# Transformer block: RWKV and sparse attention branches, gated merge, convolutional feed-forward

A Trainium2 kernel in Tile, and a series of changes to it. Each change is traced through the code, then its result is given.

The kernel normalises and transposes `x` into a high part `hh` and a low part `hl`, then projects them with weight tiles that `wload` fetches, `wsplit` splits into `whi` and `wlo`, and `wnext` hands out first in, first out. The RWKV branch runs over four head pairs and eight chunks of 64 tokens, and generators such as `fill` slip other projections between its dependent steps. The attention branch builds compressed keys and values in `compress`, and a gated merge, an output projection and a convolutional feed-forward follow. PSUM is eight banks: four of tag `mm`, two of `a` and two of `b`. Semaphores come from tracked reads and writes of each tile, and inside `tc.manual_schedule` blocks the tensor engine keeps the order of the code.

## The inputs

The reference program's inputs, by name, type and shape:

~~~text
x: float32 [1, 512, 1024]
attn_norm_g: float32 [1, 1024]
w_in: float32 [1, 1024, 5144]
rel_bias: float32 [32, 8]
q_norm_g: float32 [1, 64]
k_norm_g: float32 [1, 64]
cmp_pe_k: float32 [1, 32, 64]
cmp_w1_k: float32 [1, 2048, 256]
cmp_w2_k: float32 [1, 256, 64]
cmp_pe_v: float32 [1, 32, 64]
cmp_w1_v: float32 [1, 2048, 256]
cmp_w2_v: float32 [1, 256, 64]
rwkv_mu: float32 [1, 1792]
rwkv_w0: float32 [1, 512]
rwkv_w2: float32 [1, 64, 512]
rwkv_a0: float32 [1, 512]
rwkv_a2: float32 [1, 64, 512]
rwkv_g2: float32 [1, 128, 512]
rwkv_k_k: float32 [1, 512]
rwkv_k_a: float32 [1, 512]
rwkv_r_k: float32 [1, 8, 64]
rwkv_ln_g: float32 [1, 512]
rwkv_ln_b: float32 [1, 512]
w_proj_a: float32 [1, 512, 1024]
w_proj_b: float32 [1, 512, 1024]
w_out: float32 [1, 1024, 1024]
ffn_norm_g: float32 [1, 1024]
w_up: float32 [1, 1024, 5632]
conv_w: float32 [1, 3, 5632]
conv_b: float32 [1, 5632]
w_down: float32 [1, 2816, 1024]
~~~

## The kernel

This version passes the check below. Parts that the changes do not touch are left out, as marked.

~~~python
import math
from contextlib import ExitStack
import numpy as np
import concourse.bass as bass
import concourse.tile as tile
from concourse import mybir
from concourse._compat import with_exitstack
F32 = mybir.dt.float32
F32R = mybir.dt.float32r
I32 = mybir.dt.int32
AF = mybir.ActivationFunctionType
ALU = mybir.AluOpType
AX = mybir.AxisListType
PSUM = bass.MemoryType.PSUM
DRAM = bass.MemoryType.DRAM
S = 512
D = 1024
NT = S // 128
KT = D // 128
DH = 64
H = 8
NH2 = H // 2
C = 64
NCH = S // C
DFF = 2816
NF = DFF // 128
NCMP = 31
NEG = -1e30
NGA = 1
NGB = 7
DECAY = math.exp(-0.5)
O_Q, O_KC, O_VC, O_KS, O_VS, O_KW, O_VW, O_GATE, O_RWKV, O_GA, O_GB = (
    0, 512, 640, 768, 896, 1024, 1152, 1280, 1304, 3096, 4120)
W_SW = O_RWKV - O_KS
ROWS = {}
# ... lines 36 to 41 left out
NROWS = _n
NR0 = ROWS["ffn_norm_g"][0]
DBG = {}
def consts_array():
    p = np.arange(128)
    q = np.arange(128)
    ident = np.eye(128)
    s, t = p[:, None] % C, q[None, :] % C
    mask = np.where(q[None, :] < C, s < t, s <= t)
    ones = (p[:, None] // DH) == (q[None, :] // DH)
    cmask = p[:, None] >= np.arange(32)[None, :] * 16 + 31
    return np.concatenate([ident, mask, ones, cmask], axis=1).astype(np.float32)
def onehot_array():
    def bucket(n):
        m = np.maximum(n, 1).astype(np.float32)
        ratio = np.log(m / np.float32(16)) / np.float32(math.log(8.0))
        large = np.minimum(16 + (ratio * np.float32(16)).astype(np.int32), 31)
        return np.where(n < 16, n, large)
    dist = 255 - np.arange(384)
    oh = np.zeros((33, dist.size), np.float32)
    ok = dist >= 0
    oh[bucket(np.maximum(dist, 0)), np.arange(dist.size)] = ok
    oh[32] = ~ok
    return oh
@with_exitstack
def hybrid_block(ctx: ExitStack, tc: tile.TileContext, A: dict, out: bass.AP):
    nc = tc.nc
    v, sc, te = nc.vector, nc.scalar, nc.tensor
    def dbg(name, ap):
        if name in DBG:
            nc.sync.dma_start(DBG[name], ap)
    x_in = A["x"][0]
    w_in = A["w_in"][0]
    cp = ctx.enter_context(tc.tile_pool(name="const", bufs=1))
    ps = ctx.enter_context(tc.tile_pool(name="psum", bufs=1, space=PSUM))
    hp = ctx.enter_context(tc.tile_pool(name="hT", bufs=1))
    dp = ctx.enter_context(tc.tile_pool(name="dram", bufs=1, space=DRAM))
    wp = ctx.enter_context(tc.tile_pool(name="w", bufs=1))
    def pool(name, side="left"):
        cm = tc.tile_pool(name=name, bufs=1, side=side)
        return cm, cm.__enter__()
    def close(cm):
        cm.__exit__(None, None, None)
    def bank(tag, bufs, shape=(128, 512)):
        return ps.tile(list(shape), F32, name="ps_" + tag, tag=tag, bufs=bufs)
    def mmb():
        return bank("mm", 4)
    def pa():
        return bank("a", 2)
    def pb():
        return bank("b", 2)
    def mm(o, l, r, start, stop):
        te.matmul(o, lhsT=l, rhs=r, start=start, stop=stop)
    def act(o, i, f=AF.Copy, **kw):
        sc.activation(o, i, f, **kw)
    def tt(o, a, b, op):
        v.tensor_tensor(o, a, b, op=op)
    def ts(o, a, s1, s2, op0=ALU.mult, op1=ALU.add):
        if s2 is None:
            v.tensor_scalar(o, a, s1, None, op0=op0)
        else:
            v.tensor_scalar(o, a, s1, s2, op0=op0, op1=op1)
    def stt(o, a, s, b, op0=ALU.mult, op1=ALU.add):
        v.scalar_tensor_tensor(o, a, s, b, op0=op0, op1=op1)
    kc = cp.tile([128, 416], F32, name="kc")
    ident, mask, ones, cmask = kc[:, 0:128], kc[:, 128:256], kc[:, 256:384], kc[:, 384:416]
    prm = cp.tile([128, NROWS], F32, name="prm")
    cw = cp.tile([128, 4, 2 * NF], F32, name="cw")
    xp_cm, xp = pool("x")
    xt = xp.tile([128, NT, D], F32, name="xt")
    one = xp.tile([128, 1], F32, name="one")
    v.memset(one, 1.0)
    act(one, one, AF.Tanh)
    pr0 = xp.tile([8, 128], F32, name="pr0")
    for t in range(NT):
        nc.sync.dma_start(xt[:, t], x_in[128 * t:128 * t + 128])
    sc.dma_start(kc, A["consts"])
    sc.dma_start(pr0, A["attn_norm_g"][0].rearrange("(r p) -> r p", p=128))
    pra = xp.tile([NR0, 128], F32, name="pra")
    for name in ("rwkv_mu", "rwkv_w0", "rwkv_a0", "rwkv_k_k", "rwkv_k_a", "rwkv_r_k", "rwkv_ln_g", "rwkv_ln_b"):
        r0, n = ROWS[name]
        src = A[name]
        if name == "rwkv_r_k":
            src = src.rearrange("l h d -> l (h d)")
        nc.gpsimd.dma_start(pra[r0:r0 + n], src[0].rearrange("(r p) -> r p", p=128))
    ang = cp.tile([128, 8], F32, name="ang")
    pt = pa()
    te.transpose(pt[:, 0:8], pr0, ident[0:8, 0:8])
    v.tensor_copy(ang, pt[:, 0:8])
    def col(name, i=0):
        r0, n = ROWS[name]
        return prm[:, r0 + i:r0 + i + 1]
    def cols(name):
        r0, n = ROWS[name]
        return prm[:, r0:r0 + n]
    def rstd(ap, n, eps=1e-6, tag=""):
        p, w = ap.shape
        m, y = (cp.tile([128, 32], F32, name=k, tag=k + tag, bufs=2)[0:p, 0:w] for k in ("rs_m", "rs_y"))
        ts(m, ap, 1.0 / n, eps)
        ts(ap.bitcast(I32), m.bitcast(I32), -0.5, float(0x5f3759df))
        for i in range(3):
            tt(y, ap, ap, ALU.mult)
            stt(y, y, -0.5, m, ALU.mult, ALU.mult)
            stt(ap, y, 1.5, ap, ALU.add, ALU.mult)
    def square_sums(ss, h, xt, t, hf):
        cs = slice(512 * hf, 512 * hf + 512)
        act(h[:, cs], xt[:, t, cs], AF.Square, accum_out=ss[:, t, hf:hf + 1])
    def transposes(gcols, hh, hl, hs):
        for k in range(KT):
            pt = mmb() if k < 4 else pa() if k < 6 else pb()
            for t in range(NT):
                te.transpose(pt[:, 128 * t:128 * t + 128], hs[t][:, 128 * k:128 * k + 128], ident)
            act(hh[:, k], pt, AF.Copy, scale=gcols[:, k:k + 1])
            stt(hl[:, k], pt, gcols[:, k:k + 1], hh[:, k].bitcast(F32), ALU.mult, ALU.subtract)
    def pair_transposes(gcols, hh, hl, hs, pair):
        cs = slice(256 * pair, 256 * pair + 256)
        for k2 in range(KT // 2):
            pt = pa() if k2 < 2 else pb()
            for k in (2 * k2, 2 * k2 + 1):
                for i in range(2):
                    o = 256 * (k % 2) + 128 * i
                    te.transpose(pt[:, o:o + 128], hs[2 * pair + i][:, 128 * k:128 * k + 128], ident)
            for k in (2 * k2, 2 * k2 + 1):
                src = pt[:, 256 * (k % 2):256 * (k % 2) + 256]
                act(hh[:, k, cs], src, AF.Copy, scale=gcols[:, k:k + 1])
                stt(hl[:, k, cs], src, gcols[:, k:k + 1], hh[:, k, cs].bitcast(F32), ALU.mult, ALU.subtract)
    def norm_tiles(pool_):
        return (cp.tile([128, NT, 2], F32, name="ss", tag="ss"),
                [pool_.tile([128, D], F32, name="h", tag="h", bufs=NT) for _ in range(NT)])
    hh = hp.tile([128, KT, S], F32R, name="hh", tag="hh")
    hl = hp.tile([128, KT, S], F32R, name="hl", tag="hl")
    _, hs = norm_tiles(xp)
    ssx = xp.tile([128, NT], F32, name="ssx")
    for t in range(NT):
        act(hs[t], xt[:, t], AF.Square, accum_out=ssx[:, t:t + 1])
    for t in (0, 2):
        rstd(ssx[:, t:t + 2], D)
        ts(hs[t], xt[:, t], ssx[:, t:t + 1], None)
        if t:
            act(hs[t + 1], xt[:, t + 1], AF.Copy, scale=ssx[:, t + 1:t + 2])
        else:
            ts(hs[t + 1], xt[:, t + 1], ssx[:, t + 1:t + 2], None)
    transposes(ang, hh, hl, hs)
    pt = mmb()
    te.transpose(pt[:, 0:NR0], pra, ident[0:NR0, 0:NR0])
    v.tensor_copy(prm[:, 0:NR0], pt[:, 0:NR0])
    omm = cp.tile([128, 14], F32, name="omm")
    ts(omm, cols("rwkv_mu"), -1.0, 1.0)
    w0h = cp.tile([128, 4], F32, name="w0h")
    ts(w0h, cols("rwkv_w0"), 0.5, None)
    kah = cp.tile([128, 4], F32, name="kah")
    ts(kah, cols("rwkv_k_a"), 0.5, None)
    a0h = cp.tile([128, 4], F32, name="a0h")
    ts(a0h, cols("rwkv_a0"), 0.5, None)
    oma = cp.tile([128, 4], F32, name="oma")
    ts(oma, cols("rwkv_k_a"), -0.5, 1.0)
    dbg("hh", hh.bitcast(F32))
    dbg("hl", hl.bitcast(F32))
    def weight_tiles():
        def cols(w, o, kt=KT, eng=v):
            return w[:, o:o + 128], kt, 128, eng
        def rows(w, o, n, kt=KT, eng=v):
            step = 1024 // n
            for i, k0 in enumerate(range(0, kt, step)):
                kn = min(step, kt - k0)
                yield w[128 * k0:128 * (k0 + kn), o:o + n], kn, n, eng[i] if type(eng) is list else eng
        pool_ = nc.gpsimd
        yield cols(w_in, O_RWKV + 1536, eng=pool_)
        yield cols(w_in, O_RWKV + 1664, eng=pool_)
        for p in range(NH2):
            for o in (512, 0, 1024):
                yield cols(w_in, O_RWKV + o + 128 * p)
        yield cols(w_in, O_KC)
        yield from rows(w_in, O_Q, 512, eng=[v, pool_, ("spare", pool_), v])
        yield cols(w_in, O_VC)
        yield from rows(w_in, O_KS, 256, eng=[v, ("spare", v)])
        for m in range(NGA):
            yield cols(w_in, O_GA + 128 * m)
        yield from rows(w_in, O_KW, 280, eng=pool_)
        for m in range(NGA, KT):
            if m < 4:
                for s4 in range(m if m > NGA else 0, m + 1):
                    for s_ in "kv":
                        yield A["cmp_w1_" + s_][0][512 * s4:512 * s4 + 512], 4, 256, None
            yield cols(w_in, O_GA + 128 * m)
        for m in range(NGB):
            yield cols(w_in, O_GB + 128 * m)
        for m in range(KT):
            if m + NGB < KT:
                yield cols(w_in, O_GB + 128 * (m + NGB), eng=pool_ if m else v)
            yield cols(A["w_proj_b"][0], 128 * m, NH2, eng=pool_)
        for m in range(KT):
            yield cols(A["w_proj_a"][0], 128 * m, NH2)
        yield from rows(A["w_out"][0], 0, 512)
        yield from rows(A["w_out"][0], 512, 512, eng=())
        for f in range(NF):
            yield cols(A["w_up"][0], DFF + 128 * f)
            yield cols(A["w_up"][0], 128 * f)
        for hf in range(2):
            yield from rows(A["w_down"][0], 512 * hf, 512, NF)
    wtiles = weight_tiles()
    loads, ahead = [], []
    late = [hs[NT - 1][:, 0:1]]
    def wload():
        nxt = next(wtiles, None)
        if nxt is not None:
            src, kt, n, eng = nxt
            raw = wp.tile([128, kt, n], F32, name="raw", tag="raw", bufs=3)
            nc.sync.dma_start(raw, src.rearrange("(k p) n -> p k n", p=128))
            loads.append((raw, kt, n, eng))
    def wsplit():
        if loads:
            raw, kt, n, eng = loads.pop(0)
            if eng is None:
                ahead.append(raw)
                return
            if type(eng) is tuple:
                eng = eng[1]
                hi, lo = (spare[:, i].rearrange("p (k n) -> p k n", n=n) for i in range(2))
                act(hi, raw)
            else:
                hi = wp.tile([128, kt, n], F32R, name="whi", tag="whi", bufs=2)
                act(hi, raw)
                lo = wp.tile([128, kt, n], F32R, name="wlo", tag="wlo", bufs=2)
            if late:
                nc.gpsimd.tensor_copy(lo[:, 0, 0:1], late.pop())
            eng.tensor_tensor(lo, raw, hi.bitcast(F32), op=ALU.subtract)
            ahead.append((hi, lo))
    def wnext(kt, n):
        wload()
        if loads and loads[0][3] != ():
            wsplit()
        w = ahead.pop(0)
        assert list((w if type(w) is not tuple else w[0]).shape) == [128, kt, n]
        return w
    wload()
    wload()
    wsplit()
    close(xp_cm)
    def run(g):
        while True:
            try:
                next(g)
            except StopIteration as e:
                return e.value
    def dense_fm_g(xh, xl, kt=KT):
        hi, lo = wnext(kt, 128)
        p = mmb()
        for k in range(kt):
            mm(p, hi[:, k], xh[:, k], k == 0, False)
            mm(p, hi[:, k], xl[:, k], False, False)
            if 4 * k == 3 * kt - 4:
                yield
        for k in range(kt):
            mm(p, lo[:, k], xh[:, k], False, k == kt - 1)
        return p
    def dense_fm(xh, xl, kt=KT):
        return run(dense_fm_g(xh, xl, kt))
    gp_cm, gp = pool("tb", "right")
# ... lines 301 to 304 left out
    AR = mp.tile([128, NH2, NCH, 2, C], F32, name="AR", tag="AR")
    AB = abp.tile([128, NCH, NH2, 2, 128], F32, name="AB")
    BKT = rp.tile([128, NCH, NH2, 2, DH], F32, name="BKT")
    UV = rp.tile([128, NCH, NH2, 2, DH], F32, name="UV")
    BO = gp.tile([128, 4, S], F32, name="BO", tag="BO")
    PC = rp.tile([128, NH2, NCH], F32, name="PC")
    sg = gp.tile([128, S], F32, name="sg", tag="sg")
    g2 = gp.tile([128, 512], F32, name="g2", tag="g2")
    scanm = tp.tile([128, NCH, C], F32, name="scanm")
    v.memset(scanm, 1.0)
    v.memset(scanm[:, :, 0:1], 0.0)
    wa = tp.tile([128, 512], F32, name="wa")
# ... lines 317 to 319 left out
    def shift_mix(p, m, dst):
        mu = col("rwkv_mu", m)
        act(dst, p, AF.Copy, scale=omm[:, m:m + 1])
        stt(dst[:, 1:], p[:, :-1], mu, dst[:, 1:])
    def t2(name, bufs=1):
        return tp.tile([128, S], F32, name=name, tag=name, bufs=bufs)
# ... lines 326 to 331 left out
    prb = tp.tile([NROWS - NR0, 128], F32, name="prb")
# ... lines 333 to 343 left out
    cr = tp.tile([88, 2, 128], F32, name="cr")
# ... lines 345 to 348 left out
    def chunks(ap):
        return ap.rearrange("p (c t) -> p c t", t=C)
    def late_params():
        pt = pa()
        te.transpose(pt[:, 0:NROWS - NR0], prb, ident[0:NROWS - NR0, 0:NROWS - NR0])
        v.tensor_copy(prm[:, NR0:NROWS], pt[:, 0:NROWS - NR0])
        ts(qg8, col("q_norm_g"), 0.125, None)
        pt = pa()
        te.transpose(pt[:, 0:88], cr[:, 0], ident[0:88, 0:88])
        te.transpose(pt[:, 88:176], cr[:, 1], ident[0:88, 0:88])
        v.tensor_copy(cw.rearrange("p a f -> p (a f)"), pt[:, 0:176])
    qg8 = cp.tile([128, 1], F32, name="qg8")
    L = {}
    def front(p):
# ... lines 363 to 377 left out
        ep = tp.tile([128, NCH, C + 1], F32, name="ep", tag="ep", bufs=2)
# ... lines 379 to 384 left out
    def norms(p):
        kx = L[p]["kx"]
        kk = t2("kk", 2)
        act(kk, kx, AF.Square, scale=col("rwkv_k_k", p))
        ss = pa()
        mm(ss, ones, kk, True, True)
        rn = t2("rn", 2)
        ts(rn, ss, 1e-24, None, op0=ALU.max)
        act(rn, rn, AF.Ln)
        act(rn, rn, AF.Exp, scale=-0.5)
        L[p].update(kk=kk, rn=rn)
    def receptance(p):
        rx = t2("rx", 2)
        shift_mix(dense_fm(hh, hl), p, rx)
        L[p]["rx"] = rx
    def values_of(p):
        vx = t2("vx")
        shift_mix(dense_fm(hh, hl), 8 + p, vx)
        L[p]["vx"] = vx
    def values_tok(p):
        vx = L[p]["vx"]
        pt = pb()
        for i in range(4):
            te.transpose(pt[:, 128 * i:128 * i + 128], vx[:, 128 * i:128 * i + 128], ident)
        for r in range(2):
            for cc in range(2):
                act(UV[64 - 64 * r:128 - 64 * r, cc::2, p, r, :],
                    pt[64 * cc:64 * cc + 64].rearrange("p (c r d) -> p c r d", r=2, d=DH)[:, :, r, :])
    def vectors(p):
# ... lines 414 to 418 left out
        bh = tp.tile([128, NCH, 3, C], F32, name="bh", tag="bh")
# ... lines 420 to 455 left out
    for p in range(NH2):
# ... lines 457 to 466 left out
        if p + 2 == NH2:
            kcp = dense_fm(hh, hl)
    dbg("AR", AR)
    dbg("BO", BO)
    close(tp_cm)
    m2_cm, m2 = pool("mix2")
    sg_cm, sgp = pool("sig")
    spare = sgp.tile([128, 2, 1024], F32R, name="spare", tag="sg0")
    sg1 = sgp.tile([128, 4, S], F32, name="sg1", tag="sg1")
    tp_cm, tp = pool("rinv")
    ABq = [AB.rearrange("p c a r t -> p (c a) r t")[:, :, g, :] for g in range(2)]
    inv = tp.tile([128, 2, 32, 32], F32, name="inv", tag="inv")
    Nn, Tn = inv[:, 0], inv[:, 1]
    nc.gpsimd.memset(Tn, 0.0)
    nc.gpsimd.memset(Tn.rearrange("p t s -> p (t s)")[:, 0:1024:33], 1.0)
    for g in range(2):
        for b in range(2):
# ... lines 484 to 486 left out
    for k in range(31):
        m, n = 31 - k, k + 1
        tm = tp.tile([128, 256], F32, name="Tm", tag="Tm")
        tmv = tm[:, 0:m * n].rearrange("p (t s) -> p t s", s=n)
        stt(tmv, Nn[:, k + 1:, k:k + 1].to_broadcast([128, m, n]), 1.0,
            Tn[:, k:k + 1, 0:n].to_broadcast([128, m, n]), ALU.mult, ALU.mult)
        stt(Tn[:, k + 1:, 0:n], tmv, 1.0, Tn[:, k + 1:, 0:n], ALU.mult, ALU.add)
    def dense_tok_g(n, xh, xl, kt=KT):
        banks = [mmb() for _ in range(NT)]
        step = 1024 // n
        tiles = [list(range(k0, min(k0 + step, kt))) for k0 in range(0, kt, step)]
        def passes(parts, ts_):
            for part in range(2):
# ... lines 500 to 518 left out
    def dense_tok(*a, **kw):
        return run(dense_tok_g(*a, **kw))
    QK = m2.tile([128, 4096], F32, name="QK", tag="QK")
# ... lines 522 to 524 left out
    vt = m2.tile([128, NT, 2, 128], F32, name="vt")
    gts = m2.tile([128, NT, 24], F32, name="gts")
    qss = m2.tile([128, NT, 8], F32, name="qss")
    kss = m2.tile([128, 2, NT, 2], F32, name="kss")
    KC = m2.tile([128, 2, 2, 32], F32R, name="KC")
    def heads(ap):
        return ap.rearrange("p (h d) -> p h d", d=DH)
    def windows(a, p):
        for g in range(2):
            for r in range(2):
                act(Dc[64 * r:64 * r + 64, a, g, :], p[64 * g:64 * g + 64, r::2])
# ... lines 536 to 543 left out
    oh, rbx, vb = QK[0:33, 2048:2432], QK[0:33, 2440:2448], QK[0:8, 2560:2944]
    nc.gpsimd.memset(rbx[32:33], NEG)
    sc.dma_start(rbx[0:32], A["rel_bias"])
    sc.dma_start(oh, A["onehot"])
    pt = pa()
    mm(pt[0:8, 0:384], rbx, oh, True, True)
    act(vb, pt[0:8, 0:384])
    vd = dp.tile([8, 16 * 385], F32, name="vd")
    sc.dma_start(vd.rearrange("h (i m) -> h i m", m=385)[:, :, 0:384], vb[:, None, :].to_broadcast([8, 16, 384]))
    def kv_proj(b, n):
        bkv = yield from dense_tok_g(n, hh, hl)
        for t in range(NT):
            act(kn[:, t, b], bkv[t][:, 0:128])
            for g in range(2):
                act(bkv[t][:, 384:448], bkv[t][:, 64 * g:64 * g + 64], AF.Square, accum_out=kss[:, b, t, g:g + 1])
            act(vt[:, t, b], bkv[t][:, 128:256])
            if b == 1:
                act(gts[:, t], bkv[t][:, 256:280], AF.Tanh, scale=0.5)
        rstd(kss[:, b].rearrange("p t h -> p (t h)"), DH)
        for t in range(NT):
            nc.gpsimd.tensor_tensor(heads(kn[:, t, b]), heads(kn[:, t, b]),
                                    kss[:, b, t, :, None].to_broadcast([128, 2, DH]), op=ALU.mult)
    run(kv_proj(0, 256))
    sg0 = sgp.tile([128, 4, S], F32, name="sg0", tag="sg0")
    siga = [sg0[:, m] for m in range(4)] + [sg1[:, m] for m in range(4)]
    Y1 = sg1[:, 1:3].rearrange("p m s -> p (m s)").rearrange("p (q s) -> p q s", q=32)
    for g in range(2):
        v.transpose(Y1[64 * g:64 * g + 32].rearrange("p q s -> p s q"),
                    Tn[64 * g:64 * g + 32].rearrange("p t s -> p s t"))
    for b in (1, 0):
        for g in range(2):
            r = 64 * g + 32 * b
            v.transpose(ABq[g][r:r + 32, :, 32 * b:32 * b + 32].rearrange("p q t -> p t q"), Tn[r:r + 32])
    def half(g, b):
        return slice(64 * g + 32 * b, 64 * g + 32 * b + 32)
    def below(q0):
        ptr = [pa(), pb()]
        for i in range(16):
            for g in range(2):
                mm(ptr[g][half(g, 1), 32 * i:32 * i + 32], ABq[g][half(g, 0), q0 + i, 32:64], Y1[half(g, 0), q0 + i],
                   True, True)
        for g in range(2):
            act(Y1[half(g, 1), q0:q0 + 16].rearrange("p q s -> p (q s)"), ptr[g][half(g, 1)])
    def left(q0):
        ptr = [pa(), pb()]
        for i in range(16):
            for g in range(2):
                mm(ptr[g][half(g, 0), 32 * i:32 * i + 32], Y1[half(g, 1), q0 + i], ABq[g][half(g, 1), q0 + i, 32:64],
                   True, True)
        for g in range(2):
            act(ABq[g][half(g, 0), q0:q0 + 16, 32:64], ptr[g][half(g, 0)].rearrange("p (q t) -> p q t", t=32))
    fill = kv_proj(1, 280)
    with tc.manual_schedule(engines={mybir.EngineType.PE}):
        for m in range(NGA):
            act(siga[m], dense_fm(hh, hl))
        below(0)
        below(16)
        next(fill)
        left(0)
        next(fill)
        left(16)
# ... lines 605 to 609 left out
    for t in range(NT):
        nc.gpsimd.tensor_tensor(heads(qn[:, t]), heads(qn[:, t]), qss[:, t, :, None].to_broadcast([128, 8, DH]),
                                op=ALU.mult)
    tp_cm, tp = pool("rseq")
    kg = col("k_norm_g")
    vcb = kc[:, 128:384].rearrange("p (b d) -> p b d", d=DH)
    def compress():
        Rk = [sg1[:, 2 * a:2 * a + 2].rearrange("p m s -> p (m s)").rearrange("p (j g n) -> p j g n", j=16, g=2)
              for a in range(2)]
        for a, s_ in enumerate("kv"):
            v.memset(Rk[a][:, :, :, 31:32], 0.0)
            r0 = ROWS["cmp_pe_" + s_][0]
            for g in range(2):
                dv = Dc[:, a, g].rearrange("p (n j) -> p j n", j=8)
                for jh in range(2):
                    tt(Rk[a][:, 8 * jh:8 * jh + 8, g, 0:31], dv[:, :, jh:31 + jh],
                       prm[:, r0 + 8 * jh:r0 + 8 * jh + 8, None].to_broadcast([128, 8, 31]), ALU.add)
        cw2, hid, hidT, kcd = (QK[:, o:o + 256] for o in range(3072, 4096, 256))
        cw2 = cw2.rearrange("p (a m d) -> p a m d", a=2, m=2)
        hidT = hidT.rearrange("p (m a n) -> p m a n", m=2, a=2)
        kcd = kcd[0:32].rearrange("p (g a d) -> p g a d", g=2, a=2)
        kcs = cp.tile([32, 2], F32, name="kcs")
        yield
        hx = mmb()[:, 0:256]
        for s4 in range(4):
            w = [wnext(4, 256) for _ in range(2)]
            for j in range(4):
                for a in range(2):
                    mm(hx[64 * a:64 * a + 64], Rk[a][:, 4 * s4 + j].rearrange("p g n -> p (g n)"), w[a][:, j],
                       s4 + j == 0, s4 + j == 6)
            if s4 == 1:
                for a, s_ in enumerate("kv"):
                    nc.sync.dma_start(cw2[:, a], A["cmp_w2_" + s_][0].rearrange("(m p) d -> p m d", p=128))
            yield
        act(hid, hx, AF.Square)
        ts(hid, hid, 0.044715, 1.0)
        tt(hid, hid, hx, ALU.mult)
        act(hid, hid, AF.Tanh, scale=math.sqrt(2.0 / math.pi))
        stt(hid, hid, 1.0, hx, ALU.add, ALU.mult)
        yield
        pt = mmb()
        for m in range(2):
            te.transpose(pt[:, 128 * m:128 * m + 128], hid[:, 128 * m:128 * m + 128], ident)
        act(hidT.rearrange("p m a n -> p (m a n)"), pt[:, 0:256])
        yield
        kc_ps = mmb()
        for g in range(2):
            for m in range(2):
                mm(kc_ps[0:32, 64 * g:64 * g + 64], hidT[:, m, 0, 32 * g:32 * g + 32], cw2[:, 0, m], m == 0, m == 1)
        nc.gpsimd.memset(vcb, 0.0)
        for g in range(2):
            for e in range(2):
                bs = slice(64 * g + 32 * e, 64 * g + 32 * e + 32)
                for m in range(2):
                    mm(kc_ps[bs, 128:192], hidT[:, m, 1, 32 * g:32 * g + 32], cw2[:, 1, m], m == 0, m == 1)
                act(vcb[bs, 2 * g + e], kc_ps[bs, 128:192], AF.Copy, scale=0.5)
        for g in range(2):
            act(kcd[:, g, 0], kc_ps[0:32, 64 * g:64 * g + 64], AF.Copy, scale=0.5)
            act(kcd[:, g, 1], kcd[:, g, 0], AF.Square, accum_out=kcs[:, g:g + 1])
        rstd(kcs, DH)
        for g in range(2):
            ts(kcd[:, g, 1], kcd[:, g, 0], kcs[:, g:g + 1], None)
# ... lines 672 to 674 left out
        for g in range(2):
            te.transpose(pt[:, 32 * g:32 * g + 32], kcd[:, g].rearrange("p a d -> p (a d)"), ident[0:32, 0:32])
        ptv = pt[:, 0:64].rearrange("p (g n) -> p g n", g=2)
        act(KC[:, :, 0], ptv, AF.Copy, scale=kg)
        stt(KC[:, :, 1], ptv, kg, KC[:, :, 0].bitcast(F32), ALU.mult, ALU.subtract)
    def group_norm(c0, Ys):
        n1 = tp.tile([128, H], F32, name="n1", tag="n1", bufs=2)
        bc = n1[:, :, None].to_broadcast([128, H, DH])
        v.tensor_reduce(n1, Ys, axis=AX.X, op=ALU.add)
        ts(n1, n1, -1.0 / DH, None)
        tt(Ys, Ys, bc, ALU.add)
        sq = tp.tile([128, H, DH], F32, name="sq", tag="o", bufs=2)
        act(sq, Ys, AF.Square)
        v.tensor_reduce(n1, sq, axis=AX.X, op=ALU.add)
        rstd(n1, DH, 64e-5, "g")
        tt(Ys, Ys, bc, ALU.mult)
# ... lines 691 to 694 left out
        o = tp.tile([128, NH2, 128], F32, name="o", tag="o", bufs=2)
# ... lines 696 to 722 left out
    BT = ABf[:, 0:H * S].rearrange("p (h n) -> p h n", h=H)
    tb = [ABf[:, S * (H + m):S * (H + m) + S] for m in range(KT)]
    BC = cp.tile([128, 2, 2, 2, 56], F32, name="BC")
    def bias_rows(a):
        o = 127 - 16 * a
        nc.sync.dma_start(BT[16 * a:16 * a + 16, :, 256:512],
                          vd[:, 0:16 * 384].rearrange("h (i m) -> i h m", m=384)[:, :, o:o + 256])
    def bias_compressed():
        nc.gpsimd.memset(BC.rearrange("p j g e n -> p (j g e) n")[:, :, 31:56], NEG)
        for j in range(2):
            src = BT.rearrange("p (g j e) n -> p j g e n", g=2, j=2)[:, j]
            v.tensor_copy(BC[:, j, :, :, 0:15], src[:, :, :, 256:257].to_broadcast([128, 2, 2, 15]))
            v.tensor_copy(BC[:, j, :, :, 15:31], src[:, :, :, 271:512:16])
    fill = fill_chain()
    def hsl(r, n=64):
        return slice(64 * r, 64 * r + n)
    def x_own(c, X):
        for p in range(NH2):
            for r in range(2):
                o = hsl(1 - r)
                mm(X[hsl(r), 64 * p:64 * p + 64], AB[o, c, p, r, 0:64], UV[o, c, p, r, :], p == 0,
                   c == 0 and p == NH2 - 1)
    with tc.manual_schedule(engines={mybir.EngineType.PE}):
        M0 = Ys = gn = None
        X = pb()
        x_own(0, X)
        next(fill, None)
        for c in range(NCH):
            Y = pa()
            if M0 is not None:
                for p in range(NH2):
                    for r in range(2):
# ... lines 755 to 759 left out
            Xs = tp.tile([128, NH2, DH], F32, name="Xs", tag="Xs", bufs=2)
            v.tensor_copy(Xs, X[:, 0:256].rearrange("p (a d) -> p a d", d=DH))
            next(fill, None)
            U = pb()
# ... lines 764 to 766 left out
            act(UV[0:64, c, :, 0, :], U[0:64, 0:256].rearrange("p (a d) -> p a d", d=DH))
            v.tensor_copy(UV[64:128, c, :, 1, :], U[64:128, 0:256].rearrange("p (a d) -> p a d", d=DH))
            if c < NCH - 1:
                X = pb()
                x_own(c + 1, X)
            next(fill, None)
            if c < NCH - 1:
                Mp = pa()
                for p in range(NH2):
                    for r in range(2):
                        mm(Mp[hsl(r), 64 * p:64 * p + 64], BKT[:, c, p, r, :], UV[:, c, p, r, :], True, True)
                M1 = tp.tile([128, NH2, DH], F32, name="M", tag="M", bufs=2)
                mpv = Mp[:, 0:256].rearrange("p (a d) -> p a d", d=DH)
                pc = PC[:, :, c:c + 1].to_broadcast([128, NH2, DH])
                if M0 is None:
                    tt(M1, mpv, pc, ALU.mult)
                else:
                    tt(M1, M0, mpv, ALU.add)
                    tt(M1, M1, pc, ALU.mult)
            for p in range(NH2):
                for r in range(2):
                    mm(Y[hsl(r), 64 * p:64 * p + 64], AB[:, c, p, r, 64:128], UV[:, c, p, r, :],
                       M0 is None and p == 0, p == NH2 - 1)
            if c % 2 == 0:
                Ys = tp.tile([128, H, DH], F32, name="Ys", tag="Ys", bufs=2)
            for r in range(2):
                act(Ys[hsl(c % 2), r::2, :], Y[hsl(r), 0:256].rearrange("p (h d) -> p h d", d=DH))
            if c % 2 == 1:
                gn = group_norm(c - 1, Ys)
                if c < NCH - 1:
                    next(gn)
            M0 = M1
            if 4 <= c < 6:
                for a in range(4 * c - 16, 4 * c - 12):
                    bias_rows(a)
            if c == NCH - 2:
                bias_compressed()
            if c == NCH - 1:
                for h0 in range(0, H, 4):
                    act(BT[:, h0:h0 + 4, 0:256], BT[:, h0:h0 + 4, 256:257].to_broadcast([128, 4, 256]))
            next(fill, None)
            if gn is not None and c % 2 == 0:
                run(gn)
                gn = None
    close(rp_cm)
    qk_cm, qk = pool("qk", "right")
    qst = qk.tile([128, H, S], F32R, name="qst")
    KH = qk.tile([128, 2, 2, S], F32R, name="KH")
    KL = qk.tile([128, 2, 2, S], F32R, name="KL")
    def queries(p):
        pt = pa()
        for t in range(NT):
            te.transpose(pt[:, 128 * t:128 * t + 128], qn[:, t, 128 * p:128 * p + 128], ident)
        for r in range(2):
            i, o = slice(64 * r, 64 * r + 64), slice(64 - 64 * r, 128 - 64 * r)
            act(qst[i, 2 * p + r], pt[i], AF.Copy, scale=qg8[i])
            stt(qst[o, 2 * p + r], pt[i], qg8[i], qst[i, 2 * p + r].bitcast(F32), ALU.mult, ALU.subtract)
    def keys(b):
        pt = pb()
        for t in range(NT):
            te.transpose(pt[:, 128 * t:128 * t + 128], kn[:, t, b], ident)
        for g in range(2):
            i = slice(64 * g, 64 * g + 64)
            act(KH[i, b, g], pt[i], AF.Copy, scale=kg[i])
            stt(KL[i, b, g], pt[i], kg[i], KH[i, b, g].bitcast(F32), ALU.mult, ALU.subtract)
        for g in range(2):
            i, o = slice(64 * g, 64 * g + 64), slice(64 - 64 * g, 128 - 64 * g)
            nc.gpsimd.dma_start(KH[o, b, g], KH[i, b, g])
            nc.gpsimd.dma_start(KL[o, b, g], KL[i, b, g])
    def ob_parts(t):
        qs = slice(128 * t, 128 * t + 128)
        act(obT[:, 0, :, qs], BO[:, :, qs])
        tt(obT[:, 1, :, qs], BO[:, :, qs], obT[:, 0, :, qs].bitcast(F32), ALU.subtract)
    KTS = {mybir.EngineType.PE}
    with tc.manual_schedule(engines=KTS):
        obT = mp.tile([128, 2, NH2, S], F32R, name="obT", tag="AR")
# ... lines 843 to 861 left out
    sC2 = gp.tile([128, 512], F32, name="sC2", tag="sg").rearrange("p (a h n) -> p a h n", a=2, n=32)
    at_cm, at = pool("att")
    Ob, db, tb3 = mmb(), [mmb(), mmb()], mmb()
    nd = [0]
    def dense_steps(xh, xl, kt):
        hi, lo = wnext(kt, 128)
        p = db[nd[0] % 2]
# ... lines 869 to 879 left out
    def fillers():
        for m in range(KT):
            act(siga[m], siga[m], AF.Tanh, scale=0.5)
            if m + NGB < KT:
                act(tb[m + NGB], (yield from dense_steps(hh, hl, KT)))
                yield
            act(tb[m], tb[m], AF.Tanh, scale=0.5)
            stt(tb[m], tb[m], 1.0, (yield from dense_steps(obT[:, 0], obT[:, 1], NH2)), ALU.add, ALU.mult)
            yield
    fill = fillers()
    def filler(n):
        for _ in range(n):
            next(fill, None)
    oaT = m2.tile([128, 2, NH2, S], F32R, name="oaT", tag="QK")
    ev, tn = [0], [0]
    Ps, PTk = {}, {}
    PTs = hp.tile([128, 8, S], F32, name="PTs", tag="hh")
    Pb = [at.tile([128, 4 * S], F32, name="P0"), gp.tile([128, 4 * S], F32, name="P1", tag="BO")]
    P23 = hp.tile([128, 2, 4 * S], F32, name="P23", tag="hl")
    Pb += [P23[:, 0], P23[:, 1]]
    def evac(pt):
        PT = PTs[:, ev[0] % 8]
        if ev[0] % 2 == 0:
            act(PT, pt)
        else:
            v.tensor_copy(PT, pt)
        ev[0] += 1
        return PT
    def compressed(qt):
# ... lines 909 to 914 left out
        mx = at.tile([128, H], F32, name="mx", tag="mx", bufs=2)
# ... lines 916 to 929 left out
    def compressed_t(qt):
        sC = sC2[:, qt % 2]
        pt = pa()
        for j in range(2):
            te.transpose(pt[:, 128 * j:128 * j + 128], sC[:, 4 * j:4 * j + 4].rearrange("p h n -> p (h n)"), ident)
        act(sC.rearrange("p h n -> p (h n)"), pt[:, 0:256])
    def scores(u, n):
        qt, g, bs = u
        qs = slice(128 * qt, 128 * qt + 128)
        N = 128 * (qt + 1)
        R = 4 * len(bs)
        P = Pb[units.index(u) % 4][:, 0:R * N].rearrange("p (r n) -> p r n", n=N)
        nm = at.tile([128, 8], F32, name="nm", tag="nm", bufs=2)
        sm = at.tile([128, 8], F32, name="sm", tag="sm", bufs=2)
# ... lines 944 to 968 left out
    def turns(u):
        qt, g, bs = u
        P = Ps.pop(u)
        PTk[u] = []
        for x in range(len(bs)):
            for k in range(qt + 1):
                pt = tb3 if tn[0] % 3 == 2 else pb()
                tn[0] += 1
                for i in range(4):
                    te.transpose(pt[:, 128 * i:128 * i + 128], P[:, 4 * x + i, 128 * k:128 * k + 128], ident)
                PTk[u].append((bs[x], k, evac(pt)))
    def values(u):
        qt, g, bs = u
        qs = slice(128 * qt, 128 * qt + 128)
        O = Ob[:, 256 * g:256 * g + 256]
# ... lines 984 to 1020 left out
    mpad = me.tile([128, 48], F32, name="mpad")
    v.memset(mpad, 0.0)
    mTl = me.tile([128, KT, S], F32R, name="mTl")
    mTh = mp.tile([128, KT, S], F32R, name="mTh", tag="AR")
    for m in range(KT):
        cs = slice(128 * m, 128 * m + 128)
        pA = dense_fm(oaT[:, 0], oaT[:, 1], 4)
        ta = me.tile([128, S], F32, name="ta", tag="ta", bufs=2)
# ... lines 1029 to 1035 left out
    x1 = xr.tile([128, NT, D], F32, name="x1")
# ... lines 1037 to 1039 left out
    Wh = hp.tile([128, KT, 512], F32R, name="Wh", tag="hh")
    Wl = hp.tile([128, KT, 512], F32R, name="Wl", tag="hl")
    hh = xr.tile([128, KT, S], F32R, name="hh2")
    hl = xr.tile([128, KT, S], F32R, name="hl2")
    xpad = xr.tile([128, 32], F32, name="xpad")
    v.memset(xpad, 0.0)
    ssr = ntp.tile([128, NT], F32, name="ssr")
    gn2 = cols("ffn_norm_g")
    def add(t, hf, bank_):
        cs = slice(512 * hf, 512 * hf + 512)
        tt(x1[:, t, cs], x1[:, t, cs], bank_, ALU.add)
        square_sums(ss, hs[t], x1, t, hf)
    def norm2(pair):
        t = 2 * pair
        r = ssr[:, t:t + 2]
        tt(r, ss[:, t:t + 2, 0], ss[:, t:t + 2, 1], ALU.add)
        rstd(r, D)
        act(hs[t], x1[:, t], AF.Copy, scale=r[:, 0:1])
        ts(hs[t + 1], x1[:, t + 1], r[:, 1:2], None)
# ... lines 1059 to 1069 left out
    with tc.manual_schedule(engines=KTS):
        for t in range(NT):
            qs = slice(128 * t, 128 * t + 128)
            p = mmb()
            for w in (Wh, Wl):
                for k in range(KT):
                    mm(p, mTh[:, k, qs], w[:, k], w is Wh and k == 0, w is Wl and k == KT - 1)
                    if w is Wh:
                        mm(p, mTl[:, k, qs], w[:, k], False, False)
            add(t, 1, p)
            if t == 1:
                norm2(0)
            if t == 2:
                pair_transposes(gn2, hh, hl, hs, 0)
        norm2(1)
        lead = [mmb(), mmb()]
        tiles = [ahead.pop(0) for _ in range(2)]
        for pair in range(2):
            cs = slice(256 * pair, 256 * pair + 256)
            if pair:
                pair_transposes(gn2, hh, hl, hs, 1)
            for (hi, _), p in zip(tiles, lead):
                for k in range(KT):
                    mm(p[:, cs], hi[:, k], hh[:, k, cs], pair == 0 and k == 0, False)
                    mm(p[:, cs], hi[:, k], hl[:, k, cs], False, False)
            for (_, lo), p in zip(tiles, lead):
                for k in range(KT):
                    mm(p[:, cs], lo[:, k], hh[:, k, cs], False, pair == 1 and k == KT - 1)
    wload()
    wsplit()
# ... lines 1100 to 1105 left out
    cgv = hp.tile([128, 4, S], F32, name="cgv", tag="hh")
    aT = fp.tile([128, 2, NF, S], F32R, name="aT")
    def conv(p, f, i):
        c = cgv[:, i]
        act(c, p, AF.Identity, scale=cw[:, 2, f:f + 1], bias=cw[:, 3, f:f + 1])
        stt(c[:, 1:], p[:, :-1], cw[:, 1, f:f + 1], c[:, 1:])
        stt(c[:, 2:], p[:, :-2], cw[:, 0, f:f + 1], c[:, 2:])
        return c
    w_up = A["w_up"][0]
    for f in range(NF):
        cg = conv(dense_fm(hh, hl) if f else lead[0], NF + f, f % 2)
        act(cg, cg, AF.Silu)
        cv = conv(dense_fm(hh, hl) if f else lead[1], f, 2 + f % 2)
        tt(cv, cv, cg, ALU.mult)
        act(aT[:, 0, f], cv)
        tt(aT[:, 1, f], cv, aT[:, 0, f].bitcast(F32), ALU.subtract)
    for hf in range(2):
        cs = slice(512 * hf, 512 * hf + 512)
        bo = dense_tok(512, aT[:, 0], aT[:, 1], NF)
        for t in range(NT):
            tt(x1[:, t, cs], x1[:, t, cs], bo[t], ALU.add)
            nc.sync.dma_start(out[0][128 * t:128 * t + 128, cs], x1[:, t, cs])
    close(fp_cm)
    close(xr_cm)
_INS = ['x', 'attn_norm_g', 'w_in', 'rel_bias', 'q_norm_g', 'k_norm_g', 'cmp_pe_k', 'cmp_w1_k', 'cmp_w2_k',
        'cmp_pe_v', 'cmp_w1_v', 'cmp_w2_v', 'rwkv_mu', 'rwkv_w0', 'rwkv_w2', 'rwkv_a0', 'rwkv_a2', 'rwkv_g2',
        'rwkv_k_k', 'rwkv_k_a', 'rwkv_r_k', 'rwkv_ln_g', 'rwkv_ln_b', 'w_proj_a', 'w_proj_b', 'w_out',
        'ffn_norm_g', 'w_up', 'conv_w', 'conv_b', 'w_down']
def kernel(**inputs):
    import concourse.bacc as _bacc
    from concourse.bass_utils import run_bass_kernel_spmd as _run
    nc = _bacc.Bacc("TRN2", target_bir_lowering=False, num_devices=1)
    given = {n: np.ascontiguousarray(inputs[n]) for n in _INS}
    given["consts"] = consts_array()
    given["onehot"] = onehot_array()
    arrays, aps = {}, {}
    for n, a in given.items():
        arrays[f"in_{n}_dram"] = a
        aps[n] = nc.dram_tensor(f"in_{n}_dram", a.shape, mybir.dt.from_np(a.dtype), kind="ExternalInput").ap()
    o = nc.dram_tensor("out_0_dram", (1, S, D), F32, kind="ExternalOutput").ap()
# ... lines 1146 to 1150 left out
~~~

## The check

Each version is built for the chip and then run in the instruction-level simulator with its race detector on. The run must end, and the outputs must be finite and agree with the reference within bounds. A version can fail by a data race (a PSUM bank conflict among them), a semaphore race, a deadlock, NaN or inf, wrong values, a read of memory that it has not written, or a refusal by the build. The simulator fills memory that was never written with NaN and refuses most reads of bytes that still belong to an earlier tile. Tile gives a tile its slot at its first write; tiles of one tag take their slots in the order in which the code first writes them, while other ready work may be reordered; a deadlock over slots is found when the kernel is built.

## Change 1, to the kernel above

~~~diff
--- before.py
+++ after.py
@@ -67,6 +67,7 @@
 def hybrid_block(ctx: ExitStack, tc: tile.TileContext, A: dict, out: bass.AP):
     nc = tc.nc
     v, sc, te = nc.vector, nc.scalar, nc.tensor
+    NWARM = 22
     def dbg(name, ap):
         if name in DBG:
             nc.sync.dma_start(DBG[name], ap)
@@ -109,13 +110,15 @@
     cw = cp.tile([128, 4, 2 * NF], F32, name="cw")
     xp_cm, xp = pool("x")
     xt = xp.tile([128, NT, D], F32, name="xt")
+    eps1 = xp.tile([128, 1], F32, name="eps1")
+    v.memset(eps1, 1e-6)
     one = xp.tile([128, 1], F32, name="one")
     v.memset(one, 1.0)
-    act(one, one, AF.Tanh)
+    act(one, one, AF.Sqrt)
     pr0 = xp.tile([8, 128], F32, name="pr0")
     for t in range(NT):
         nc.sync.dma_start(xt[:, t], x_in[128 * t:128 * t + 128])
-    sc.dma_start(kc, A["consts"])
+    sc.dma_start(ident, A["consts"][:, 0:128])
     sc.dma_start(pr0, A["attn_norm_g"][0].rearrange("(r p) -> r p", p=128))
     pra = xp.tile([NR0, 128], F32, name="pra")
     for name in ("rwkv_mu", "rwkv_w0", "rwkv_a0", "rwkv_k_k", "rwkv_k_a", "rwkv_r_k", "rwkv_ln_g", "rwkv_ln_b"):
~~~

The change adds an unused `NWARM`, sets up an `eps1` tile, turns the warm-up activation on `one` from `Tanh` to `Sqrt`, and narrows the load of `kc` from `A["consts"]` to the `ident` columns. Two things are to be checked: whether no later step depends on the value that `act` leaves in `one`, and whether `mask`, `ones` and `cmask` are written before their first readers.

`one` is a [128, 1] tile of pool `xp`: `v.memset(one, 1.0)` fills it, and `act(one, one, AF.Sqrt)` rewrites it with the root of 1. Every line from its allocation to `close(xp_cm)` is printed, and that activation is the last one that names it. `eps1` is filled by its own memset, and `NWARM` is only assigned. The first place holds.

`kc` has 416 columns, and the line that the diff narrows was the load of all of them. `ident` is `kc[:, 0:128]`, so 288 columns stay unloaded: `mask` at 128 to 255, `ones` at 256 to 383, `cmask` at 384 to 415. In `norms`, `mm(ss, ones, kk, True, True)` takes the whole of `ones` as its stationary operand in the RWKV pair work. `nc.gpsimd.memset(vcb, 0.0)` does reach columns 128 to 383, but it stands in `compress`, behind work in `QK`, a tile allocated only after the pair loop.

So `ones` is read before anything has written it. On a chip the sums would be formed with leftover SBUF bytes.

Verdict: it reads memory that it has not written, or goes out of bounds.

Result: the version read memory that it had not written, or went out of bounds.

~~~text
RuntimeError: Attempt to read data for sbuf tensor kc_69 (id: 6) accessed memory that's uninitialized
~~~

## Change 2, to the kernel above

~~~diff
--- before.py
+++ after.py
@@ -662,6 +662,9 @@
                 bs = slice(64 * g + 32 * e, 64 * g + 32 * e + 32)
                 for m in range(2):
                     mm(kc_ps[bs, 128:192], hidT[:, m, 1, 32 * g:32 * g + 32], cw2[:, 1, m], m == 0, m == 1)
+        for g in range(2):
+            for e in range(2):
+                bs = slice(64 * g + 32 * e, 64 * g + 32 * e + 32)
                 act(vcb[bs, 2 * g + e], kc_ps[bs, 128:192], AF.Copy, scale=0.5)
         for g in range(2):
             act(kcd[:, g, 0], kc_ps[0:32, 64 * g:64 * g + 64], AF.Copy, scale=0.5)
@@ -1088,8 +1091,8 @@
             cs = slice(256 * pair, 256 * pair + 256)
             if pair:
                 pair_transposes(gn2, hh, hl, hs, 1)
-            for (hi, _), p in zip(tiles, lead):
-                for k in range(KT):
+            for k in range(KT):
+                for (hi, _), p in zip(tiles, lead):
                     mm(p[:, cs], hi[:, k], hh[:, k, cs], pair == 0 and k == 0, False)
                     mm(p[:, cs], hi[:, k], hl[:, k, cs], False, False)
             for (_, lo), p in zip(tiles, lead):
@@ -1120,11 +1123,13 @@
         act(aT[:, 0, f], cv)
         tt(aT[:, 1, f], cv, aT[:, 0, f].bitcast(F32), ALU.subtract)
     for hf in range(2):
-        cs = slice(512 * hf, 512 * hf + 512)
         bo = dense_tok(512, aT[:, 0], aT[:, 1], NF)
         for t in range(NT):
-            tt(x1[:, t, cs], x1[:, t, cs], bo[t], ALU.add)
-            nc.sync.dma_start(out[0][128 * t:128 * t + 128, cs], x1[:, t, cs])
+            n = 256 if hf and t == NT - 1 else 512
+            for c0 in range(0, 512, n):
+                cs = slice(512 * hf + c0, 512 * hf + c0 + n)
+                tt(x1[:, t, cs], x1[:, t, cs], bo[t][:, c0:c0 + n], ALU.add)
+                (sc if c0 else nc.sync).dma_start(out[0][128 * t:128 * t + 128, cs], x1[:, t, cs])
     close(fp_cm)
     close(xr_cm)
 _INS = ['x', 'attn_norm_g', 'w_in', 'rel_bias', 'q_norm_g', 'k_norm_g', 'cmp_pe_k', 'cmp_w1_k', 'cmp_w2_k',
~~~

The change issues all `vcb` matmuls before their copies, swaps the loops over `k` and `lead`, and stores the last output tile in two halves on two queues. Two things are to be checked: whether each finished sum in `kc_ps` survives the later `start` matmuls until `act` copies it, and whether each `lead` bank still gets one `start` matmul, ahead of all its others.

Each pair of `g` and `e` puts two matmuls, a starting one at `m == 0` and an adding one at `m == 1`, into `kc_ps[bs, 128:192]`. `bs` begins at partition 0, 32, 64 or 96 and spans 32, one quadrant each. The Trainium skill, page "PSUM — Partial Sum Buffer", states that a starting matmul clears written-bits, not data, and only in the quadrants it writes. Each finished sum thus survives the later starts. The key sums in `kc_ps[0:32, 0:128]` are complete before quadrant 0 is started again, and the `act` copies depend on the matmuls.

The `lead` banks are two separate `mmb()` draws. With `k` outermost, `pair == 0 and k == 0` is true once per bank, on that bank's first matmul. It clears the whole bank's bits, so at `pair` 1 the first matmul into columns 256 to 511 overwrites and the others add.

At `hf` 1 and `t` 3, `n` is 256, and `c0` takes 0 and 256. The two stores cover disjoint halves, each behind its own `tt`.

Verdict: it passes the check.

Result: the version passed the check.

## Change 3, to the kernel above

~~~diff
--- before.py
+++ after.py
@@ -115,7 +115,7 @@
     pr0 = xp.tile([8, 128], F32, name="pr0")
     for t in range(NT):
         nc.sync.dma_start(xt[:, t], x_in[128 * t:128 * t + 128])
-    sc.dma_start(kc, A["consts"])
+    sc.dma_start(ident, A["consts"][:, 0:128])
     sc.dma_start(pr0, A["attn_norm_g"][0].rearrange("(r p) -> r p", p=128))
     pra = xp.tile([NR0, 128], F32, name="pra")
     for name in ("rwkv_mu", "rwkv_w0", "rwkv_a0", "rwkv_k_k", "rwkv_k_a", "rwkv_r_k", "rwkv_ln_g", "rwkv_ln_b"):
@@ -124,6 +124,7 @@
         if name == "rwkv_r_k":
             src = src.rearrange("l h d -> l (h d)")
         nc.gpsimd.dma_start(pra[r0:r0 + n], src[0].rearrange("(r p) -> r p", p=128))
+    nc.gpsimd.dma_start(kc[:, 128:416], A["consts"][:, 128:416])
     ang = cp.tile([128, 8], F32, name="ang")
     pt = pa()
     te.transpose(pt[:, 0:8], pr0, ident[0:8, 0:8])
~~~

The change splits the load of `kc` in two: `ident` on the `sc` queue, and columns 128 to 415 on the `gpsimd` queue after the `pra` loads. Two things are to be checked: whether the two transfers together write every column of `kc` that is read, and whether each reader of `mask`, `ones` and `cmask`, and the later overwrite through `vcb`, is ordered after the second transfer.

`kc` is [128, 416], and `consts_array` concatenates 128, 128, 128 and 32 columns. The `sc` transfer writes columns 0 to 127 through `ident`; the `gpsimd` transfer writes `kc[:, 128:416]` from the same columns of `A["consts"]`. That is 128 plus 288 columns, 416 in all, with no overlap and no gap, so every column that a reader can name is written.

All lines between the allocation of `kc` and the second transfer are printed, and none reads `kc`. The first transpose, with `ident[0:8, 0:8]`, comes after both. Every use of `mask`, `ones` or `cmask`, such as `mm(ss, ones, kk, True, True)`, is therefore a tracked read after a write and gets a wait. That wait is for the full increment of 16, which the Trainium skill, page "DMA: Bandwidth & Descriptors", gives as the sign that all data has landed.

`nc.gpsimd.memset(vcb, 0.0)` overwrites columns 128 to 383 and is a tracked write after that write, so it too waits for completion instead of relying on the shared queue. `cmask`, at 384 to 415, lies outside `vcb`.

Verdict: it passes the check.

Result: the version passed the check.

## Change 4, to the kernel above

~~~diff
--- before.py
+++ after.py
@@ -212,11 +212,11 @@
             for o in (512, 0, 1024):
                 yield cols(w_in, O_RWKV + o + 128 * p)
         yield cols(w_in, O_KC)
-        yield from rows(w_in, O_Q, 512, eng=[v, pool_, ("spare", pool_), v])
+        yield from rows(w_in, O_Q, 512, eng=[v, pool_, "spare", v])
         yield cols(w_in, O_VC)
-        yield from rows(w_in, O_KS, 256, eng=[v, ("spare", v)])
+        yield from rows(w_in, O_KS, 256)
         for m in range(NGA):
-            yield cols(w_in, O_GA + 128 * m)
+            yield cols(w_in, O_GA + 128 * m, eng=pool_)
         yield from rows(w_in, O_KW, 280, eng=pool_)
         for m in range(NGA, KT):
             if m < 4:
@@ -255,9 +255,9 @@
             if eng is None:
                 ahead.append(raw)
                 return
-            if type(eng) is tuple:
-                eng = eng[1]
-                hi, lo = (spare[:, i].rearrange("p (k n) -> p k n", n=n) for i in range(2))
+            if eng == "spare":
+                eng = nc.gpsimd
+                hi, lo = spare[:, 0], spare[:, 1]
                 act(hi, raw)
             else:
                 hi = wp.tile([128, kt, n], F32R, name="whi", tag="whi", bufs=2)
@@ -471,7 +471,7 @@
     close(tp_cm)
     m2_cm, m2 = pool("mix2")
     sg_cm, sgp = pool("sig")
-    spare = sgp.tile([128, 2, 1024], F32R, name="spare", tag="sg0")
+    spare = sgp.tile([128, 2, 2, 512], F32R, name="spare", tag="sg0")
     sg1 = sgp.tile([128, 4, S], F32, name="sg1", tag="sg1")
     tp_cm, tp = pool("rinv")
     ABq = [AB.rearrange("p c a r t -> p (c a) r t")[:, :, g, :] for g in range(2)]
~~~

The change reshapes `spare` to hold only the third `O_Q` tile, marks it by a string, returns the second `O_KS` tile to `whi` and `wlo`, and moves the first `O_GA` split to `pool_`. Two things are to be checked: whether the last reads of `spare` precede the first write of `sg0`, and whether two slots each of `whi` and `wlo` suffice through `kv_proj(0, 256)`.

`spare` is now [128, 2, 2, 512], 2048 elements per partition, as `sg0` is with 4 × 512; both use tag `sg0` with one slot. `spare[:, 0]` and `spare[:, 1]` are [128, 2, 512], the shape of an `O_Q` tile. `weight_tiles` yields four `O_Q` tiles, then `O_VC`, two `O_KS` tiles and the first `O_GA`, and `ahead.pop(0)` keeps that order. The first write of `sg0` is `act(siga[m], dense_fm(hh, hl))`, which consumes the `O_GA` tile, five places behind the tile in `spare`. `sg0` takes the slot only after `spare`'s readers are done, and these need nothing from `sg0`.

In `kv_proj(0, 256)`, one `wnext` returns the first `O_KS` tile and splits the second into the slot that `O_VC` leaves. The next returns the second and splits the `O_GA` tile, whose `whi` and `wlo` wait for the first `O_KS` tile. The matmuls that read both `O_KS` tiles are traced by `run` before the `dense_fm` that reads `O_GA`, so nothing they need waits on that split. Two slots suffice.

Verdict: it passes the check.

Result: the version passed the check.
